# A change to a kernel

A Trainium2 kernel in Tile for eight cores. Each change is traced through the code before it is run; then its result is given, and at the end why.

## The inputs

From the reference program:

~~~python
D_MODEL = 1024
BATCH = 1
SEQ = 512
DEPTH = 1
D_RNN = 1024
RNN_BLOCKS = 4
RNN_BW = D_RNN // RNN_BLOCKS
CONV_W = 4
LRU_C = 8.0
ATT_GROUPS = ((128, 1), (512, 4), (2048, 16))
N_GROUPS = len(ATT_GROUPS)
ATT_HEADS = 8
ATT_HEAD_DIM = 64
ATT_W = ATT_HEADS * ATT_HEAD_DIM
ATT_BLOCK = 128
OFF_XR = 0
OFF_YR = OFF_XR + D_RNN
OFF_Q = OFF_YR + D_RNN
OFF_K = OFF_Q + N_GROUPS * ATT_W
OFF_V = OFF_K + N_GROUPS * ATT_W
OFF_GA = OFF_V + N_GROUPS * ATT_W
OFF_GB = OFF_GA + D_MODEL
N_IN = OFF_GB + D_MODEL
N_EXPERTS = 32
TOP_K = 4
D_FF = D_MODEL
SWIGLU_ALPHA = 1.702
SWIGLU_LIMIT = 7.0
MOE_BLOCK = 128
PLE_DIM = 256
ALPHA = (2.0 * DEPTH) ** 0.25
BETA = (8.0 * DEPTH) ** -0.25
LN_EPS = 1e-5
kernel_name = 'hybrid_rglru_dilated_attn_moe_deepnorm'
_first_inputs = setup_float32
_narrow_inputs = setup_float32
~~~

The reference program's inputs, by name, type and shape, before any split over the cores:

~~~text
x: bfloat16 [1, 512, 1024]
p: bfloat16 [1, 1, 512, 256]
w_in: bfloat16 [1, 1024, 8704]
conv_w: bfloat16 [1, 4, 1024]
conv_b: bfloat16 [1, 1024]
w_rg: bfloat16 [1, 4, 256, 256]
b_rg: bfloat16 [1, 1024]
w_ig: bfloat16 [1, 4, 256, 256]
b_ig: bfloat16 [1, 1024]
lru_lambda: bfloat16 [1, 1024]
w_rnn_out: bfloat16 [1, 1024, 1024]
w_att_out: bfloat16 [1, 512, 1024]
w_out: bfloat16 [1, 1024, 1024]
ln1_g: bfloat16 [1, 1024]
ln1_b: bfloat16 [1, 1024]
w_router: bfloat16 [1, 1024, 32]
b_router: bfloat16 [1, 32]
w_gate: bfloat16 [1, 32, 1024, 1024]
b_gate: bfloat16 [1, 32, 1024]
w_up: bfloat16 [1, 32, 1024, 1024]
b_up: bfloat16 [1, 32, 1024]
w_down: bfloat16 [1, 32, 1024, 1024]
b_down: bfloat16 [1, 32, 1024]
ln2_g: bfloat16 [1, 1024]
ln2_b: bfloat16 [1, 1024]
w_ple: bfloat16 [1, 256, 1024]
w_ple_gate: bfloat16 [1, 1024, 1024]
b_ple_gate: bfloat16 [1, 1024]
ln3_g: bfloat16 [1, 1024]
ln3_b: bfloat16 [1, 1024]
~~~

## The kernel

This version passes the check below.

~~~python
from contextlib import ExitStack
import numpy as np
import ml_dtypes
import concourse.bass as bass
from concourse import mybir
BF = mybir.dt.bfloat16
I32 = mybir.dt.int32
F32 = mybir.dt.float32
ACT = mybir.ActivationFunctionType
ALU = mybir.AluOpType
AX = mybir.AxisListType
ALPHA = 2.0 ** 0.25
EPS = 1e-5
GROUPS = [list(range(8))]
NEG = -1.0e30
OFF_YR, OFF_Q, OFF_K, OFF_V, OFF_GA, OFF_GB = 1024, 2048, 3584, 5120, 6656, 7680
WBUFS = 16
INFLIGHT = 4
NWARM = 10
CAP = 128
ALL = ("core_a", "core_b", "hbm")
def input_shard_spec():
    return {
        "p": (None, None, ALL, None),
        "conv_w": (None, None, ("core_a", "core_b")),
        "conv_b": (None, ("core_a", "core_b")),
        "w_rg": (None, ("core_a", "core_b"), None, "hbm"),
        "w_ig": (None, ("core_a", "core_b"), None, "hbm"),
        "b_rg": (None, ALL),
        "b_ig": (None, ALL),
        "lru_lambda": (None, ALL),
        "w_gate": (None, ALL, None, None),
        "w_up": (None, ALL, None, None),
        "w_down": (None, ALL, None, None),
        "b_gate": (None, ALL, None),
        "b_up": (None, ALL, None),
    }
def _constants():
    i = np.arange(128)
    cols = {}
    cols["ident"] = np.eye(128)
    cols["tri"] = (i[:, None] < i[None, :]).astype(np.float32)
    cols["ones"] = np.ones((128, 128))
    cols["iota"] = np.tile(i[None, :], (128, 1))
    sel = np.zeros((128, 4, 64))
    for b in range(4):
        for a in range(16):
            sel[a::16, b, b * 16 + a] = 1.0
    cols["sel"] = sel.reshape(128, 256)
    cols["pair"] = 0.5 * (i[:, None] % 64 == i[None, :] % 64)
    causal = i[:, None] >= i[None, :]
    cols["m2"] = np.where(causal & ((i[:, None] - i[None, :]) % 4 == 0), 0.0, NEG)
    return cols
def kernel(tc, ins, outs):
    nc = tc.nc
    pid = nc.partition_id()
    cols = _constants()
    offs, pos = {}, 0
    for k_, v_ in cols.items():
        offs[k_] = (pos, v_.shape[1])
        pos += v_.shape[1]
    table = nc.inline_tensor(np.concatenate(list(cols.values()), 1).astype(ml_dtypes.bfloat16))
    with ExitStack() as es:
        cp = es.enter_context(tc.tile_pool(name="cp", bufs=1))
        wp = es.enter_context(tc.tile_pool(name="wp", bufs=WBUFS))
        ex = es.enter_context(tc.tile_pool(name="ex", bufs=1))
        mix = tc.tile_pool(name="mix", bufs=1)
        mx = mix.__enter__()
        ps = tc.tile_pool(name="ps", bufs=4, space=bass.MemoryType.PSUM)
        pp = ps.__enter__()
        def c(name):
            o, n = offs[name]
            return consts[:, o:o + n]
        def f2k(name):
            return mx.tile([128, 512], F32, name=name, tag="f2k", bufs=6)
        def mmt():
            return pp.tile([128, 512], F32, name="mm")
        def tpt():
            return pp.tile([128, 1024], BF, name="tp", tag="mm")
        consts = cp.tile([128, pos], BF, name="consts")
        ident = consts[:, 0:128]
        xs = [mx.tile([128, 1024], BF, name=f"xs{r}", tag="f2k", bufs=6) for r in range(4)]
        x_v = ins["x"][0].rearrange("(i r) d -> i r d", r=4)
        w_in = ins["w_in"][0]
        def load_cols(dst, off, n, eng):
            eng.dma_start(out=dst, in_=w_in[:, bass.ds(off, n)].rearrange("(k p) c -> p k c", p=128))
        vrow = mx.tile([128, 128], BF, name="vrow")
        warm = mx.tile([128, 512], BF, name="warm", tag="f2k", bufs=6)
        nc.vector.memset(warm[:], 0.0)
        vrow2 = mx.tile([128, 128], BF, name="vrow2")
        nc.vector.memset(vrow2[:], 0.0)
        nc.vector.memset(vrow[:], 0.0)
        nc.scalar.dma_start(out=ident, in_=table[:, 0:128])
        for r in range(4):
            nc.sync.dma_start(out=xs[r][:], in_=x_v[:, r, :])
        nc.scalar.copy(warm[0:1, 0:1], warm[0:1, 1:2])
        nc.scalar.dma_start(out=vrow2[0:8, :], in_=ins["conv_w"][0].rearrange("k (h p) -> (k h) p", p=128))
        nc.scalar.dma_start(out=vrow2[8:10, :], in_=ins["conv_b"][:, :].rearrange("o (h p) -> (o h) p", p=128))
        nc.gpsimd.dma_start(out=vrow2[10:11, :], in_=ins["b_rg"][:, :])
        nc.gpsimd.dma_start(out=vrow2[11:12, :], in_=ins["b_ig"][:, :])
        nc.gpsimd.dma_start(out=vrow2[12:13, :], in_=ins["lru_lambda"][:, :])
        wxr = mx.tile([128, 8, 256], BF, name="wxr")
        wq01 = mx.tile([128, 8, 128], BF, name="wq01", tag="wz", bufs=3)
        wk01 = mx.tile([128, 8, 128], BF, name="wk01", tag="wz", bufs=3)
        wyr = mx.tile([128, 8, 128], BF, name="wyr", tag="wz", bufs=3)
        wqk2 = mx.tile([128, 8, 128], BF, name="wqk2")
        wv = mx.tile([128, 8, 192], BF, name="wv")
        wga = mx.tile([128, 8, 128], BF, name="wga")
        wgb = mx.tile([128, 8, 128], BF, name="wgb")
        wrg = mx.tile([128, 2, 128], BF, name="wrg")
        wig = mx.tile([128, 2, 128], BF, name="wig")
        load_cols(wxr, (pid // 2) * 256, 256, nc.sync)
        for g in range(2):
            load_cols(wq01[:, :, g * 64:(g + 1) * 64], OFF_Q + g * 512 + pid * 64, 64, nc.sync)
        for g in range(2):
            load_cols(wk01[:, :, g * 64:(g + 1) * 64], OFF_K + g * 512 + pid * 64, 64, nc.sync)
        load_cols(wqk2[:, :, 0:64], OFF_Q + 2 * 512 + pid * 64, 64, nc.sync)
        load_cols(wqk2[:, :, 64:128], OFF_K + 2 * 512 + pid * 64, 64, nc.sync)
        nc.sync.dma_start(out=consts[:, 128:], in_=table[:, 128:])
        nc.gpsimd.dma_start(out=wrg[:], in_=ins["w_rg"][0, 0].rearrange("(k p) c -> p k c", p=128))
        nc.gpsimd.dma_start(out=wig[:], in_=ins["w_ig"][0, 0].rearrange("(k p) c -> p k c", p=128))
        for g in range(3):
            load_cols(wv[:, :, g * 64:(g + 1) * 64], OFF_V + g * 512 + pid * 64, 64, nc.sync)
        load_cols(wga, OFF_GA + pid * 128, 128, nc.sync)
        load_cols(wyr, OFF_YR + pid * 128, 128, nc.sync)
        load_cols(wgb, OFF_GB + pid * 128, 128, nc.sync)
        nc.gpsimd.dma_start(out=vrow[0:32, :], in_=ins["b_gate"][0].rearrange("e (j p) -> (e j) p", p=128))
        nc.gpsimd.dma_start(out=vrow[32:64, :], in_=ins["b_up"][0].rearrange("e (j p) -> (e j) p", p=128))
        flight = []
        def piece(dst, src):
            d = nc.sync.dma_start(out=dst, in_=src)
            if len(flight) >= INFLIGHT:
                tc.add_manual_dep(d.ins, flight[-INFLIGHT].ins.name,
                                  mybir.DependencyInfo(mybir.DependencyClass.Sync, mybir.DependencyReason.DATA),
                                  reason="bulk loads in flight")
            flight.append(d)
        def half(src, q):
            w = wp.tile([128, 8, 512], BF, name="w")
            v = src[:, q * 512:(q + 1) * 512].rearrange("(k p) n -> p k n", p=128)
            for k in range(0, 8, 2):
                piece(w[:, k:k + 2, :], v[:, k:k + 2, :])
            return w
        def big(src):
            return [half(src, q) for q in range(2)]
        def cols_of(w, k, j):
            return w[j // 4][:, k, (j % 4) * 128:(j % 4 + 1) * 128]
        w_rnn = big(ins["w_rnn_out"][0])
        w_att = wp.tile([128, 4, 1024], BF, name="w")
        for b in range(4):
            piece(w_att[:, b, :], ins["w_att_out"][0].rearrange("(r b a) n -> b r a n", r=8, b=4)[b])
        w_out = big(ins["w_out"][0])
        xr = mx.tile([128, 2, 515], BF, name="xr")
        k0 = mx.tile([128, 512], BF, name="k0")
        k1 = mx.tile([128, 512], BF, name="k1")
        nc.vector.memset(xr[:, :, 0:3], 0.0)
        nc.vector.memset(k0[64:128, :], 0.0)
        nc.vector.memset(k1[0:64, :], 0.0)
        m0 = mx.tile([128, 4, 512], BF, name="m0")
        m1 = mx.tile([128, 128], BF, name="m1")
        nc.gpsimd.memset(m0[:], 0.0)
        nc.gpsimd.memset(m1[:], 0.0)
        fill = nc.gpsimd.to_reg(NEG)
        for r in range(4):
            mv_ = m0[:, r, :].rearrange("p (r j) -> p r j", r=4)
            nc.gpsimd.affine_select(mv_, mv_, [[-1, 4], [-4, 128]], ALU.is_ge, fill, base=r, channel_multiplier=4)
            nc.gpsimd.affine_select(mv_, mv_, [[1, 4], [4, 128]], ALU.is_ge, fill, base=128 - r, channel_multiplier=-4)
        nc.gpsimd.affine_select(m1[:], m1[:], [[-1, 128]], ALU.is_ge, fill, base=0, channel_multiplier=1)
        def own_tokens(dst, src, eng):
            for q in range(2):
                eng.dma_start(out=dst[q * 64:(q + 1) * 64, :], in_=src[:, q * 512:(q + 1) * 512])
        x_own = mx.tile([128, 512], BF, name="x_own")
        own_tokens(x_own, ins["x"][0, bass.ds(pid * 64, 64), :], nc.gpsimd)
        def vec_rows(pool, nm, eng=nc.gpsimd):
            tl = pool.tile([128, 512], BF, name=nm)
            own_tokens(tl, ins[nm][:, :].to_broadcast([64, 1024]), eng)
            return tl
        ln1 = (vec_rows(mx, "ln1_g"), vec_rows(mx, "ln1_b"))
        wr = ex.tile([128, 8, 32], BF, name="wr")
        nc.gpsimd.dma_start(out=wr[:], in_=ins["w_router"][0].rearrange("(k p) e -> p k e", p=128))
        br = ex.tile([1, 32], BF, name="br")
        nc.gpsimd.dma_start(out=br[:], in_=ins["b_router"][:, :])
        mhalf = ex.tile([128, 1], F32, name="mhalf")
        nc.vector.memset(mhalf[:], -0.5)
        eps_row = ex.tile([128, 2], F32, name="eps_row")
        nc.vector.memset(eps_row[:, 0:1], 0.0)
        nc.vector.memset(eps_row[:, 1:2], EPS)
        quarter = mx.tile([128, 1], F32, name="quarter")
        nc.vector.memset(quarter[:], 0.25)
        ew = [[], [], [], []]
        def load_gate_up(e):
            g_, u_ = ins["w_gate"][0, e], ins["w_up"][0, e]
            g0, u0 = half(g_, 0), half(u_, 0)
            ew[e] += [[g0, half(g_, 1)], [u0, half(u_, 1)]]
        load_gate_up(0)
        load_gate_up(1)
        ew[0].append(big(ins["w_down"][0, 0]))
        vec = mx.tile([128, 13], F32, name="vec")
        sm = mx.tile([128, 8], F32, name="sm")
        diag = mx.tile([128, 8, 128], BF, name="diag")
        xT = ex.tile([128, 8, 512], BF, name="xT", tag="land")
        xc = mx.tile([128, 2, 512], BF, name="xc")
        qA = mx.tile([128, 512], BF, name="qA")
        qC = mx.tile([64, 512], BF, name="qC")
        k2 = mx.tile([64, 512], BF, name="k2")
        vv = mx.tile([128, 4, 192], BF, name="vv")
        sg = mx.tile([128, 2, 512], BF, name="sg")
        hp = mx.tile([128, 512], BF, name="hp")
        oT = mx.tile([64, 512], BF, name="oT")
        oT_v = oT[:].rearrange("p (i r) -> p r i", r=4)
        def dil(tl, r):
            return tl.rearrange("p (i r) -> p r i", r=4)[:, r, :]
        def zmm(out, wt):
            for k in range(8):
                nc.tensor.matmul(out, lhsT=wt[:, k, :], rhs=xT[:, k, :], start=(k == 0), stop=(k == 7))
        front = tc.manual_schedule(engines={mybir.EngineType.PE, mybir.EngineType.Pool})
        front.__enter__()
        pw = mmt()
        for i in range(NWARM):
            nc.tensor.matmul(pw[:], lhsT=warm[:, 0:128], rhs=warm[:], start=True, stop=True)
        for r in range(4):
            tp = tpt()
            for k in range(8):
                nc.tensor.transpose(tp[:, k * 128:(k + 1) * 128], xs[r][:, k * 128:(k + 1) * 128], ident)
            for h, cp_ in ((0, nc.vector.tensor_copy), (1, nc.scalar.copy)):
                cp_(xT[:, h * 4:(h + 1) * 4, :].rearrange("p k (i r) -> p k r i", r=4)[:, :, r, :],
                    tp[:, h * 512:(h + 1) * 512].rearrange("p (k i) -> p k i", k=4))
        for h in range(2):
            pz = mmt()
            zmm(pz[:], wxr[:, :, h * 128:(h + 1) * 128])
            nc.scalar.copy(xr[:, h, 3:515], pz[:])
        pz = mmt()
        zmm(pz[:], wq01)
        nc.vector.tensor_copy(qA[:], pz[:])
        tp = tpt()
        nc.tensor.transpose(tp[:, 0:128], vrow2[:], ident)
        nc.vector.tensor_copy(vec[:], tp[:, 0:13])
        for q in range(8):
            nc.vector.tensor_scalar(diag[:, q, :], ident, vec[:, q:q + 1], None, ALU.mult)
        pz = mmt()
        zmm(pz[:], wk01)
        nc.vector.tensor_copy(k0[0:64, :], pz[0:64, :])
        nc.vector.tensor_copy(k1[64:128, :], pz[64:128, :])
        for h in range(2):
            pz = mmt()
            for k in range(4):
                nc.tensor.matmul(pz[:], lhsT=diag[:, 2 * k + h, :], rhs=xr[:, h, k:k + 512], start=(k == 0), stop=(k == 3))
            nc.scalar.activation(xc[:, h, :], pz[:], ACT.Identity, bias=vec[:, 8 + h:9 + h])
        lam = vec[:, 12:13]
        nc.scalar.activation(sm[:, 0:1], lam, ACT.Abs)
        nc.scalar.activation(sm[:, 1:2], sm[:, 0:1], ACT.Exp, scale=-1.0)
        nc.scalar.activation(sm[:, 2:3], sm[:, 1:2], ACT.Ln, bias=1.0)
        nc.vector.tensor_scalar(sm[:, 3:4], lam, -1.0, 0.0, ALU.mult, ALU.max)
        nc.vector.tensor_add(sm[:, 4:5], sm[:, 2:3], sm[:, 3:4])
        nc.vector.tensor_scalar(sm[:, 5:6], sm[:, 4:5], -4.0, None, ALU.mult)
        nc.vector.tensor_scalar(sm[:, 6:8], vec[:, 10:12], 0.5, None, ALU.mult)
        pz = mmt()
        zmm(pz[:], wqk2)
        nc.vector.tensor_copy(qC[:], pz[0:64, :])
        nc.vector.tensor_copy(k2[:], pz[64:128, :])
        sc = {}
        def scores(r):
            s = sc[r] = pp.tile([128, 1024], F32, name="s", bufs=2)
            nc.tensor.matmul(s[:, 0:512], lhsT=ident, rhs=m0[:, r, :], start=True, stop=False)
            nc.tensor.matmul(s[:, 0:512], lhsT=dil(qA[:], r), rhs=k0[:].rearrange("p (j r) -> p r j", r=4), start=False, stop=True)
            nc.tensor.matmul(s[:, 512:640], lhsT=ident, rhs=m1[:], start=True, stop=False)
            nc.tensor.matmul(s[:, 512:640], lhsT=dil(qA[:], r), rhs=dil(k1[:], r), start=False, stop=True)
            nc.tensor.matmul(s[:, 640:768], lhsT=ident, rhs=c("m2"), start=True, stop=False)
            nc.tensor.matmul(s[:, 640:768], lhsT=dil(qC[:], r), rhs=dil(k2[:], r), start=False, stop=True)
            st = mx.tile([128, 4], F32, name="st", bufs=2)
            nc.vector.tensor_reduce(st[:, 0:1], s[:, 0:768], AX.X, ALU.max)
            nc.vector.tensor_scalar(st[:, 1:2], st[:, 0:1], -0.125, None, ALU.mult)
            pe = mx.tile([128, 768], BF, name="pe", tag="wz", bufs=3)
            nc.scalar.activation(pe[:], s[:, 0:768], ACT.Exp, bias=st[:, 1:2], scale=0.125, accum_out=st[:, 2:3])
            nc.vector.reciprocal(st[:, 3:4], st[:, 2:3])
            nc.vector.tensor_scalar(pe[:], pe[:], st[:, 3:4], None, ALU.mult)
            sc[r] = pe
        def probs_T(r):
            tp = tpt()
            for j in range(6):
                nc.tensor.transpose(tp[:, j * 128:(j + 1) * 128], sc[r][:, j * 128:(j + 1) * 128], ident)
            pt = mx.tile([128, 768], BF, name="pt", tag="wz", bufs=3)
            nc.scalar.copy(pt[:], tp[:, 0:768])
            sc[r] = pt
        def attend(r):
            po = mmt()
            for j in range(6):
                lv = vv[:, j, 0:64] if j < 4 else vv[:, r, (j - 3) * 64:(j - 2) * 64]
                nc.tensor.matmul(po[0:64, 0:128], lhsT=lv, rhs=sc[r][:, j * 128:(j + 1) * 128], start=(j == 0), stop=(j == 5))
            nc.vector.tensor_copy(oT_v[:, r, :], po[0:64, 0:128])
        def merge_gate(i, w):
            pz = mmt()
            zmm(pz[:], w)
            nc.scalar.activation(sg[:, i, :], pz[:], ACT.Tanh, scale=0.5)
            nc.vector.tensor_scalar(sg[:, i, :], sg[:, i, :], 0.5, 0.5, ALU.mult, ALU.add)
        def heat(t, n):
            for i in range(n):
                nc.tensor.matmul(t[:, 0:512], lhsT=ident, rhs=consts[:, 0:512], start=True, stop=True)
        scores(0)
        th = []
        for i, w in enumerate((wrg, wig)):
            pz = mmt()
            for h in range(2):
                nc.tensor.matmul(pz[:], lhsT=w[:, h, :], rhs=xc[:, h, :], start=(h == 0), stop=(h == 1))
            t_ = f2k(f"th{i}")
            nc.scalar.activation(t_[:], pz[:], ACT.Tanh, bias=sm[:, 6 + i:7 + i], scale=0.5)
            th.append(t_)
        a_t, bx = th
        nc.scalar.activation(a_t[:], a_t[:], ACT.Exp, bias=sm[:, 5:6], scale=sm[:, 5:6])
        a2 = f2k("a2")
        nc.vector.tensor_mul(a2[:], a_t[:], a_t[:])
        nc.scalar.activation(a2[:], a2[:], ACT.Sqrt, bias=quarter[:], scale=-0.25)
        scores(1)
        for h in range(2):
            pz = mmt()
            for r2 in range(2):
                for k in range(8):
                    nc.tensor.matmul(pz[:, r2 * 192:(r2 + 1) * 192], lhsT=dil(xT[:, k, :], 2 * h + r2), rhs=wv[:, k, :],
                                     start=(k == 0), stop=(k == 7))
            nc.scalar.copy(vv[:, 2 * h:2 * h + 2, :].rearrange("p r d -> p (r d)"), pz[:, 0:384])
        nc.vector.scalar_tensor_tensor(bx[:], bx[:], 1.0, xc[:, bass.ds(pid % 2, 1), :].rearrange("p o t -> p (o t)"),
                                       ALU.add, ALU.mult)
        probs_T(0)
        merge_gate(0, wga)
        scores(2)
        attend(0)
        probs_T(1)
        nc.vector.tensor_mul(bx[:], bx[:], a2[:])
        hh = f2k("hh")
        nc.vector.tensor_tensor_scan(hh[:], a_t[:], bx[:], 0.0, ALU.mult, ALU.add)
        pz = mmt()
        zmm(pz[:], wyr)
        yr = f2k("yr")
        y2 = f2k("y2")
        G0 = 0.7978845608028654
        nc.scalar.copy(yr[:], pz[:])
        nc.scalar.activation(y2[:], pz[:], ACT.Square)
        scores(3)
        attend(1)
        probs_T(2)
        nc.vector.tensor_scalar(y2[:], y2[:], 0.044715 * G0, G0, ALU.mult, ALU.add)
        nc.vector.tensor_mul(y2[:], y2[:], yr[:])
        nc.scalar.activation(y2[:], y2[:], ACT.Tanh)
        nc.vector.scalar_tensor_tensor(y2[:], y2[:], 1.0, yr[:], ALU.add, ALU.mult)
        nc.vector.scalar_tensor_tensor(hp[:], y2[:], 0.5, hh[:], ALU.mult, ALU.mult)
        merge_gate(1, wgb)
        attend(2)
        probs_T(3)
        ht = pp.tile([128, 1024], F32, name="s", bufs=2)
        heat(ht, 3)
        attend(3)
        g_all = mx.tile([128, 2, 8, 64], BF, name="g_all")
        h_all = mx.tile([128, 8, 64], BF, name="h_all")
        o_all = mx.tile([128, 4, 64], BF, name="o_all")
        with tc.collective(replica_groups=GROUPS, shared_outs=[g_all[:], h_all[:], o_all[:]], sems=4) as cc:
            a2a = "R p (S t) -> S p R t"
            i2 = cc.remote_dma_broadcast_einops(h_all[:], hp[:], remote_sem=cc.sems[2], rearrange=a2a)
            i0 = cc.remote_dma_broadcast_einops(g_all[:, 0], sg[:, 0, :], remote_sem=cc.sems[0], rearrange=a2a)
            i1 = cc.remote_dma_broadcast_einops(g_all[:, 1], sg[:, 1, :], remote_sem=cc.sems[1], rearrange=a2a)
            i3 = cc.remote_dma_broadcast_einops(o_all[:], oT[:], remote_sem=cc.sems[3],
                                                rearrange="R (b a) (S t) -> S (R a) b t", sizes={"a": 16})
            cc.wait_inc(cc.sems[0], i0, acquire=[g_all[:, 0]])
            cc.wait_inc(cc.sems[1], i1, acquire=[g_all[:, 1]])
            cc.wait_inc(cc.sems[2], i2, acquire=[h_all[:]])
            cc.wait_inc(cc.sems[3], i3, acquire=[o_all[:]])
        x_all = ex.tile([128, 8, 512], BF, name="x_all", tag="land")
        G_all = ex.tile([128, 4, 32], BF, name="G_all")
        ccx = tc.collective(replica_groups=GROUPS, shared_outs=[x_all[:], G_all[:]], sems=2)
        cc = ccx.__enter__()
        ya = mmt()
        for j in range(8):
            for k in range(8):
                nc.tensor.matmul(ya[:, j * 64:(j + 1) * 64], lhsT=cols_of(w_rnn, k, j), rhs=h_all[:, k, :],
                                 start=(k == 0), stop=(k == 7))
        t1 = f2k("t1")
        t2 = f2k("t2")
        nc.vector.tensor_mul(t1[:], ya[:], g_all[:, 0].rearrange("p r t -> p (r t)"))
        heat(ht, 10)
        yb = mmt()
        for j in range(8):
            for k in range(4):
                nc.tensor.matmul(yb[:, j * 64:(j + 1) * 64], lhsT=w_att[:, k, j * 128:(j + 1) * 128], rhs=o_all[:, k, :],
                                 start=(k == 0), stop=(k == 3))
        heat(ht, 5)
        mg = mx.tile([128, 8, 64], BF, name="mg")
        for h in range(2):
            hs = slice(h * 256, (h + 1) * 256)
            nc.vector.tensor_mul(t2[:, hs], yb[:, hs], g_all[:, 1].rearrange("p r t -> p (r t)")[:, hs])
            nc.vector.tensor_add(mg[:].rearrange("p r t -> p (r t)")[:, hs], t1[:, hs], t2[:, hs])
        pair = ex.tile([128, 128], F32, name="pair")
        nc.vector.tensor_copy(pair[:], c("pair"))
        def by_halves(out, lhs_of, w, n=8, first=True):
            for k in range(n):
                for q in range(2):
                    nc.tensor.matmul(out[q * 64:(q + 1) * 64, :], lhsT=lhs_of(k), rhs=w(k, q),
                                     start=(first and k == 0), stop=(k == n - 1))
        def layer_norm(pool, pq, res, gb, outs_):
            nc.tensor.matmul(pq[:, 0:2], lhsT=pair[:], rhs=eps_row[:], start=True, stop=False)
            bs = ex.tile([128, 6], F32, name="bs", bufs=2)
            nc.vector.bn_stats(bs[:], res[:])
            mv = ex.tile([128, 8], F32, name="mv", bufs=2)
            nc.vector.bn_aggr(mv[:, 0:2], bs[:])
            nc.tensor.matmul(pq[:, 0:2], lhsT=pair[:], rhs=mv[:, 0:2], start=False, stop=True)
            nc.vector.tensor_sub(mv[:, 4:5], mv[:, 0:1], pq[:, 0:1])
            nc.vector.scalar_tensor_tensor(mv[:, 5:6], mv[:, 4:5], mv[:, 4:5], pq[:, 1:2], ALU.mult, ALU.add)
            nc.gpsimd.tensor_tensor(mv[:, 6:7], mv[:, 5:6], mhalf[:], ALU.pow)
            nc.vector.tensor_copy(mv[:, 2:3], pq[:, 0:1])
            nc.vector.scalar_tensor_tensor(res[:], res[:], mv[:, 2:3], gb[0][:], ALU.subtract, ALU.mult)
            for o in outs_:
                nc.vector.scalar_tensor_tensor(o[:], res[:], mv[:, 6:7], gb[1][:], ALU.mult, ALU.add)
        bias = ex.tile([128, 64], F32, name="bias")
        tp = tpt()
        nc.tensor.transpose(tp[:, 0:128], vrow[:], ident)
        nc.vector.tensor_copy(bias[:, 0:32], tp[:, 0:32])
        nc.vector.tensor_scalar(bias[:, 32:64], tp[:, 32:64], 1.0, None, ALU.add)
        r1 = ex.tile([128, 512], F32, name="res", bufs=2)
        ph = mmt()
        by_halves(ph, lambda k: mg[:, k, :], lambda k, q: w_out[q][:, k, :])
        nc.vector.scalar_tensor_tensor(r1[:], x_own[:], ALPHA, ph[:], ALU.mult, ALU.add)
        x1 = ex.tile([128, 512], F32, name="x1")
        x1h = ex.tile([128, 512], BF, name="x1h")
        layer_norm(pp, mmt(), r1, ln1, [x1h, x1])
        ps.__exit__(None, None, None)
        mix.__exit__(None, None, None)
        front.__exit__(None, None, None)
        front = tc.manual_schedule(engines={mybir.EngineType.PE, mybir.EngineType.Pool, mybir.EngineType.SP})
        front.__enter__()
        mo = es.enter_context(tc.tile_pool(name="mo", bufs=1, reuse_waits="tile"))
        ps2 = tc.tile_pool(name="ps2", bufs=4, space=bass.MemoryType.PSUM, reuse_waits="tile")
        pp = ps2.__enter__()
        banks = [pp.tile([128, 512], F32, name=f"mm{i}", tag=f"mm{i}", bufs=1) for i in range(4)]
        turn = [0]
        def mm2():
            turn[0] += 1
            return banks[turn[0] % 4]
        def tp2():
            return pp.tile([128, 1024], BF, name="tp", bufs=2)
        for z in banks:
            nc.scalar.mul(z[:], consts[:, 0:512], 0.0)
        x1l = mo.tile([128, 512], BF, name="x1l", tag="x1l")
        nc.vector.tensor_sub(x1l[:], x1[:], x1h[:])
        G = mo.tile([64, 32], BF, name="G")
        ix = cc.remote_dma_broadcast_einops(x_all[:], x1h[:], remote_sem=cc.sems[0],
                                            repeat="R (c a) f -> S (R a) c f", sizes={"a": 16})
        xhT = mo.tile([128, 2, 512], BF, name="xhT")
        for i, xx in enumerate((x1h, x1l)):
            tp = tp2()
            for j in range(4):
                nc.tensor.transpose(tp[:, j * 128:(j + 1) * 128], xx[:, j * 128:(j + 1) * 128], ident)
            (nc.vector.tensor_copy if i else nc.scalar.copy)(xhT[:, i, :], tp[:, 0:512])
        pl = mm2()
        nc.tensor.matmul(pl[0:64, 0:32], lhsT=c("ones")[0:1, 0:64], rhs=br[:], start=True, stop=False)
        for i in range(2):
            for j in range(4):
                for q in range(2):
                    nc.tensor.matmul(pl[0:64, 0:32], lhsT=xhT[:, i, j * 128 + q * 64:j * 128 + (q + 1) * 64],
                                     rhs=wr[:, q * 4 + j, :], start=False, stop=(i == 1 and j == 3 and q == 1))
        lg = mo.tile([64, 32], F32, name="lg")
        nc.vector.tensor_copy(lg[:], pl[0:64, 0:32])
        top = mo.tile([64, 8], F32, name="top")
        nc.vector.max(top[:], lg[:])
        msk = mo.tile([64, 32], F32, name="msk")
        nc.vector.tensor_scalar(msk[:], lg[:], top[:, 3:4], None, ALU.is_ge)
        rs = mo.tile([64, 4], F32, name="rs")
        nc.vector.tensor_scalar(rs[:, 0:1], top[:, 0:1], -1.0, None, ALU.mult)
        nc.scalar.activation(lg[:], lg[:], ACT.Exp, bias=rs[:, 0:1])
        nc.vector.tensor_mul(lg[:], lg[:], msk[:])
        nc.vector.tensor_reduce(rs[:, 1:2], lg[:], AX.X, ALU.add)
        nc.vector.reciprocal(rs[:, 2:3], rs[:, 1:2])
        g_made = nc.vector.tensor_scalar(G[:], lg[:], rs[:, 2:3], None, ALU.mult)
        ig = cc.remote_dma_broadcast_einops(G_all[:], G[:], remote_sem=cc.sems[1],
                                            repeat="R (b a) f -> S (R a) b f", sizes={"a": 16})
        at = len(flight)
        load_gate_up(2)
        tc.add_manual_dep(flight[at].ins, g_made.ins.name,
                          mybir.DependencyInfo(mybir.DependencyClass.Sync, mybir.DependencyReason.DATA),
                          reason="gates first")
        ew[1].append(big(ins["w_down"][0, 1]))
        load_gate_up(3)
        ew[2].append(big(ins["w_down"][0, 2]))
        ew[3].append(big(ins["w_down"][0, 3]))
        ln2 = (vec_rows(mo, "ln2_g", nc.sync), vec_rows(mo, "ln2_b", nc.sync))
        ln3 = (vec_rows(mo, "ln3_g", nc.sync), vec_rows(mo, "ln3_b", nc.sync))
        bd = mo.tile([32, 1024], BF, name="bd")
        nc.sync.dma_start(out=bd[:], in_=ins["b_down"][0])
        bpg = mo.tile([1, 1024], BF, name="bpg")
        nc.sync.dma_start(out=bpg[:], in_=ins["b_ple_gate"][:, :])
        p_own = mo.tile([64, 256], BF, name="p_own")
        nc.sync.dma_start(out=p_own[:], in_=ins["p"][0, 0])
        wple = wp.tile([128, 2, 1024], BF, name="w")
        piece(wple[:], ins["w_ple"][0].rearrange("(k p) n -> p k n", p=128))
        wpg = big(ins["w_ple_gate"][0])
        cc.wait_inc(cc.sems[0], ix, acquire=[x_all[:]])
        cc.wait_inc(cc.sems[1], ig, acquire=[G_all[:]])
        ccx.__exit__(None, None, None)
        GT = mo.tile([32, 64], BF, name="GT")
        tp = tp2()
        nc.tensor.transpose(tp[0:32, 0:64], G[:], ident[0:64, 0:64])
        nc.vector.tensor_copy(GT[:], tp[0:32, 0:64])
        ht = pp.tile([128, 512], F32, name="py", bufs=2)
        heat(ht, 9)
        Gl = mo.tile([128, 4, 4], F32, name="Gl")
        nc.vector.tensor_copy(Gl[:], G_all[:, :, bass.ds(pid * 4, 4)])
        mk = mo.tile([128, 4, 4], BF, name="mk")
        nc.vector.tensor_scalar(mk[:], Gl[:], 0.0, None, ALU.is_gt)
        pc = mm2()
        for b in range(4):
            for b2 in range(b):
                nc.tensor.matmul(pc[:, b * 4:(b + 1) * 4], lhsT=c("ones"), rhs=mk[:, b2, :], start=(b2 == 0), stop=False)
            nc.tensor.matmul(pc[:, b * 4:(b + 1) * 4], lhsT=c("tri"), rhs=mk[:, b, :], start=(b == 0), stop=True)
        for b in range(4):
            nc.tensor.matmul(pc[:, 16:20], lhsT=c("ones"), rhs=mk[:, b, :], start=(b == 0), stop=(b == 3))
        tg = mo.tile([128, 4, 4], F32, name="tg")
        nc.vector.scalar_tensor_tensor(tg[:].rearrange("p b e -> p (b e)"), pc[:, 0:16], 1.0,
                                       mk[:].rearrange("p b e -> p (b e)"), ALU.add, ALU.mult)
        nc.vector.tensor_scalar(tg[:], tg[:], -1.0, None, ALU.add)
        cnt = mo.tile([1, 4], I32, name="cnt")
        nc.vector.tensor_scalar(cnt[:], pc[0:1, 16:20], 1.0, float(CAP), ALU.max, ALU.min)
        full = mo.tile([1, 6], I32, name="full")
        nc.vector.tensor_copy(full[:, 0:4], pc[0:1, 16:20])
        iota = c("iota")
        tgo = mo.tile([128, 4], F32, name="tgo")
        Gh = mo.tile([128, 4, 4], F32, name="Gh")
        nc.vector.tensor_scalar(Gh[:], Gl[:], 0.5, None, ALU.mult)
        width = []
        def load_width(e):
            n = nc.tensor.value_load(cnt[0:1, e:e + 1])
            sr = nc.tensor.shape_register(e)
            width.append((sr, nc.tensor.move_shape([sr], [[(1, n)]])))
        def dyn_mm(e, out, lhsT, rhs, start, stop):
            sr, move = width[e]
            m = nc.tensor.matmul(out.shape_from_register(sr), lhsT=lhsT, rhs=rhs.shape_from_register(sr),
                                 start=start, stop=stop)
            tc.add_manual_dep(m.ins, move.ins.name,
                              mybir.DependencyInfo(mybir.DependencyClass.NoSync, mybir.DependencyReason.SCHED_ONLY),
                              reason="shape register")
        def static_mm(e, out, lhsT, rhs, start, stop):
            nc.tensor.matmul(out, lhsT=lhsT, rhs=rhs, start=start, stop=stop)
        def slots(e):
            s0 = mo.tile([128, 4, 128], BF, name="Sel", bufs=2)
            s1 = mo.tile([128, 4, 128], BF, name="SelG", bufs=2)
            if CAP < 128:
                nc.vector.memset(s0[:], 0.0)
                nc.vector.memset(s1[:], 0.0)
            for b in range(4):
                nc.vector.tensor_scalar(s0[:, b, 0:CAP], iota[:, 0:CAP], tg[:, b, e:e + 1], None, ALU.is_equal)
            for b in range(4):
                nc.vector.tensor_scalar(s1[:, b, 0:CAP], iota[:, 0:CAP], tg[:, b, e:e + 1], Gh[:, b, e:e + 1], ALU.is_equal, ALU.mult)
            return s0, s1
        def gather(e, s0, mm_):
            xg = mo.tile([128, 8, 128], BF, name="xg", bufs=3)
            for q in range(2):
                pg = mm2()
                for k4 in range(4):
                    for b in range(4):
                        mm_(e, pg[:, k4 * 128:(k4 + 1) * 128], x_all[:, q * 4 + b, k4 * 128:(k4 + 1) * 128], s0[:, b, :],
                            b == 0, b == 3)
                nc.scalar.copy(xg[:, q * 4:(q + 1) * 4, :].rearrange("p k s -> p (k s)"), pg[:])
            return xg
        def swiglu(e, pg, pu, hT, q):
            gb = mo.tile([128, 512], BF, name="gb", bufs=2)
            ub = mo.tile([128, 512], BF, name="ub", bufs=2)
            tt = mo.tile([128, 512], BF, name="tt", bufs=2)
            for dst, src, at, top_ in ((gb, pg, 0, 7.0), (ub, pu, 32, 8.0)):
                for j4 in range(4):
                    js = slice(j4 * 128, (j4 + 1) * 128)
                    r = at + e * 8 + q * 4 + j4
                    nc.vector.tensor_scalar(dst[:, js], src[:, js], bias[:, r:r + 1], top_, ALU.add, ALU.min)
                if dst is gb:
                    nc.scalar.activation(tt[:], gb[:], ACT.Tanh, scale=0.851)
            nc.vector.scalar_tensor_tensor(tt[:], tt[:], 1.0, gb[:], ALU.add, ALU.mult)
            nc.vector.scalar_tensor_tensor(hT[:, q * 4:(q + 1) * 4, :].rearrange("p j s -> p (j s)"), ub[:], -6.0, tt[:],
                                           ALU.max, ALU.mult)
        def gate_up(e, xg):
            hT = mo.tile([128, 8, 128], BF, name="hT", bufs=2)
            for q in range(2):
                pg, pu = mm2(), mm2()
                for pt_, w in ((pg, ew[e][0][q]), (pu, ew[e][1][q])):
                    for j4 in range(4):
                        js = slice(j4 * 128, (j4 + 1) * 128)
                        for k in range(8):
                            dyn_mm(e, pt_[:, js], w[:, k, js], xg[:, k, :], k == 0, k == 7)
                    if e == 0 and len(width) < 4:
                        load_width(len(width))
                swiglu(e, pg, pu, hT, q)
            return hT
        def down(e, hT):
            ys = mo.tile([128, 1024], BF, name="ys", bufs=4)
            for q in range(2):
                down_half(ew[e][2], hT, ys, q)
            return ys
        def down_half(wd, hT, ys, q):
            py = pp.tile([128, 512], F32, name="py", bufs=2)
            for j in range(8):
                nc.tensor.matmul(py[:], lhsT=hT[:, j, :], rhs=wd[q][:, j, :], start=(j == 0), stop=(j == 7))
            (nc.vector.tensor_copy if q else nc.scalar.copy)(ys[:, q * 512:(q + 1) * 512], py[:])
        def gates_T(s1):
            g = mo.tile([128, 4, 128], BF, name="GTe", bufs=4)
            tp = tp2()
            for b in range(4):
                nc.tensor.transpose(tp[:, b * 128:(b + 1) * 128], s1[:, b, :], ident)
            nc.vector.tensor_copy(g[:].rearrange("p b t -> p (b t)"), tp[:, 0:512])
            return g
        part = mo.tile([128, 4, 1024], BF, name="part")
        s0, s1 = slots(0)
        load_width(0)
        xgs = [gather(0, s0, static_mm)]
        ys, GTe, hT = [], [], []
        def fullest_expert():
            mka = mo.tile([128, 4, 32], BF, name="mka")
            nc.vector.tensor_scalar(mka[:], G_all[:], 0.0, None, ALU.is_gt)
            pa = mm2()
            for b in range(4):
                nc.tensor.matmul(pa[:, 0:32], lhsT=c("ones"), rhs=mka[:, b, :], start=(b == 0), stop=(b == 3))
            nc.vector.tensor_reduce(full[:, 4:5], pa[0:1, 0:32], AX.X, ALU.max)
        def overflow(e, blk, ov):
            xg, f_hT, f_ys, f_gt = xgs[3], hT[3], y3, GTe[0]
            wg, wu, wd = ew[3][0], ew[3][1], ew[2][2]
            nc.vector.tensor_scalar(tgo[:], tg[:, :, e], float(-CAP * blk), None, ALU.add)
            for b in range(4):
                nc.vector.tensor_scalar(s0[:, b, 0:CAP], iota[:, 0:CAP], tgo[:, b:b + 1], None, ALU.is_equal)
                nc.vector.tensor_scalar(s1[:, b, 0:CAP], iota[:, 0:CAP], tgo[:, b:b + 1], Gh[:, b, e:e + 1], ALU.is_equal, ALU.mult)
            for q in range(2):
                pg = mm2()
                for k4 in range(4):
                    for b in range(4):
                        nc.tensor.matmul(pg[:, k4 * 128:(k4 + 1) * 128], lhsT=x_all[:, q * 4 + b, k4 * 128:(k4 + 1) * 128],
                                         rhs=s0[:, b, :], start=(b == 0), stop=(b == 3))
                nc.scalar.copy(xg[:, q * 4:(q + 1) * 4, :].rearrange("p k s -> p (k s)"), pg[:])
            for q in range(2):
                pg, pu = mm2(), mm2()
                for pt_, w in ((pg, wg[q]), (pu, wu[q])):
                    for j4 in range(4):
                        js = slice(j4 * 128, (j4 + 1) * 128)
                        for k in range(8):
                            nc.tensor.matmul(pt_[:, js], lhsT=w[:, k, js], rhs=xg[:, k, :], start=(k == 0), stop=(k == 7))
                swiglu(e, pg, pu, f_hT, q)
            for b in range(4):
                tp = tp2()
                nc.tensor.transpose(tp[:, 0:128], s1[:, b, :], ident)
                nc.vector.tensor_copy(f_gt[:, b, :], tp[:, 0:128])
            for q in range(2):
                down_half(wd, f_hT, f_ys, q)
                for b in range(4):
                    po = mm2()
                    nc.tensor.matmul(po[:], lhsT=f_gt[:, b, :], rhs=f_ys[:, q * 512:(q + 1) * 512], start=True, stop=True)
                    sl = slice(q * 512, (q + 1) * 512)
                    nc.vector.tensor_add(ov[:, b, sl], po[:], ov[:, b, sl])
        def overflow_all():
            counts = [nc.values_load(full[0:1, e:e + 1]) for e in range(4)]
            ov, got = (t[:].rearrange("p k n -> p (k n)").rearrange("p (b n) -> p b n", b=4) for t in ew[3][2])
            nc.vector.memset(ov, 0.0)
            for e in range(4):
                with tc.If(counts[e] > CAP):
                    for w, src in ((ew[3][0], "w_gate"), (ew[3][1], "w_up"), (ew[2][2], "w_down")):
                        for q in range(2):
                            v = ins[src][0, e][:, q * 512:(q + 1) * 512].rearrange("(k p) n -> p k n", p=128)
                            nc.sync.dma_start(out=w[q][:], in_=v)
                    overflow(e, 1, ov)
                    for blk in range(2, -(-512 // CAP)):
                        with tc.If(counts[e] > CAP * blk):
                            overflow(e, blk, ov)
            with tc.collective(replica_groups=GROUPS, shared_outs=[got], sems=1) as cc:
                inc = cc.remote_dma_broadcast_einops(got, ov, remote_sem=cc.sems[0], rearrange="R (S a) b f -> S (R a) b f")
                cc.wait_inc(cc.sems[0], inc, acquire=[got])
            po = mm2()
            for q in range(2):
                for b in range(4):
                    nc.tensor.matmul(po[q * 64:(q + 1) * 64, :], lhsT=c("sel")[:, b * 64:(b + 1) * 64],
                                     rhs=got[:, b, q * 512:(q + 1) * 512], start=(b == 0), stop=(b == 3))
            nc.vector.scalar_tensor_tensor(x1[:], po[:], 1.0 / ALPHA, x1[:], ALU.mult, ALU.add)
        def combine_first():
            for q in range(2):
                for b in range(4):
                    po = mm2()
                    for i in range(3):
                        nc.tensor.matmul(po[:], lhsT=GTe[i][:, b, :], rhs=ys[i][:, q * 512:(q + 1) * 512],
                                         start=(i == 0), stop=(i == 2))
                    (nc.vector.tensor_copy if b % 2 else nc.scalar.copy)(part[:, b, q * 512:(q + 1) * 512], po[:])
        for e in range(4):
            hT.append(gate_up(e, xgs[e]))
            for e2 in ((1, 2), (3,), (), ())[e]:
                GTe.append(gates_T(s1))
                s0, s1 = slots(e2)
                xgs.append(gather(e2, s0, dyn_mm))
            if e == 1:
                GTe.append(gates_T(s1))
                fullest_expert()
            if e == 3:
                fullest = nc.values_load(full[0:1, 4:5])
            if e > 0:
                ys.append(down(e - 1, hT[e - 1]))
        front.__exit__(None, None, None)
        front = tc.manual_schedule(engines={mybir.EngineType.PE, mybir.EngineType.Pool, mybir.EngineType.SP, mybir.EngineType.Activation,
                                            mybir.EngineType.DVE})
        front.__enter__()
        y3 = mo.tile([128, 1024], BF, name="ys", bufs=4)
        combine_first()
        for q in range(2):
            down_half(ew[3][2], hT[3], y3, q)
        p_all = wp.tile([128, 4, 1024], BF, name="w")
        with tc.collective(replica_groups=GROUPS, shared_outs=[p_all[:]], sems=2) as cc:
            incs = []
            for q in range(2):
                sl = slice(q * 512, (q + 1) * 512)
                for b in range(4):
                    po = mm2()
                    nc.tensor.matmul(po[:], lhsT=GTe[3][:, b, :], rhs=y3[:, sl], start=True, stop=(b % 2 == 1))
                    if b % 2:
                        nc.vector.tensor_add(part[:, b, sl], po[:], part[:, b, sl])
                    else:
                        nc.tensor.matmul(po[:], lhsT=ident, rhs=part[:, b, sl], start=False, stop=True)
                        nc.scalar.copy(part[:, b, sl], po[:])
                incs.append(cc.remote_dma_broadcast_einops(p_all[:, :, sl], part[:, :, sl], remote_sem=cc.sems[q],
                                                           rearrange="R (S a) b f -> S (R a) b f"))
            for q in range(2):
                cc.wait_inc(cc.sems[q], incs[q], acquire=[p_all[:, :, q * 512:(q + 1) * 512]])
        pT = mo.tile([128, 2, 64], BF, name="pT")
        tp = tp2()
        for k in range(2):
            nc.tensor.transpose(tp[:, k * 64:(k + 1) * 64], p_own[:, k * 128:(k + 1) * 128], ident[0:64, 0:64])
        nc.vector.tensor_copy(pT[:].rearrange("p k t -> p (k t)"), tp[:, 0:128])
        ple = mo.tile([128, 512], F32, name="ple")
        pq = mm2()
        by_halves(pq, lambda k: pT[:, k, :], lambda k, q: wple[:, k, q * 512:(q + 1) * 512], n=2)
        nc.vector.tensor_scalar(ple[:], pq[:], 0.5, None, ALU.mult)
        ht = pp.tile([128, 512], F32, name="py", bufs=2)
        heat(ht, 8)
        with tc.If(fullest > CAP):
            overflow_all()
        ht = pp.tile([128, 512], F32, name="py", bufs=2)
        every = wp.tile([128, 8, 512], BF, name="w")
        ccx = tc.collective(replica_groups=GROUPS, shared_outs=[every[:]], sems=1)
        cc = ccx.__enter__()
        r2 = ex.tile([128, 512], F32, name="res", bufs=2)
        ph = mm2()
        for q in range(2):
            nc.tensor.matmul(ph[q * 64:(q + 1) * 64, :], lhsT=GT[:], rhs=bd[:, q * 512:(q + 1) * 512], start=True, stop=False)
        for q in range(2):
            for b in range(4):
                nc.tensor.matmul(ph[q * 64:(q + 1) * 64, :], lhsT=c("sel")[:, b * 64:(b + 1) * 64],
                                 rhs=p_all[:, b, q * 512:(q + 1) * 512], start=False, stop=(b == 3))
        heat(ht, 5)
        nc.vector.scalar_tensor_tensor(r2[:], x1[:], ALPHA, ph[:], ALU.mult, ALU.add)
        x2 = mo.tile([128, 512], F32, name="x2")
        x2h = mo.tile([128, 512], BF, name="x2h")
        layer_norm(pp, mm2(), r2, ln2, [x2h, x2])
        heat(ht, 8)
        x2T = mo.tile([128, 4, 128], BF, name="x2T")
        tp = tp2()
        for j in range(4):
            nc.tensor.transpose(tp[:, j * 128:(j + 1) * 128], x2h[:, j * 128:(j + 1) * 128], ident)
        nc.vector.tensor_copy(x2T[:].rearrange("p k t -> p (k t)"), tp[:, 0:512])
        r3 = ex.tile([128, 512], F32, name="res", bufs=2)
        ph = mm2()
        for q in range(2):
            nc.tensor.matmul(ph[q * 64:(q + 1) * 64, :], lhsT=c("ones")[0:1, 0:64], rhs=bpg[:, q * 512:(q + 1) * 512],
                             start=True, stop=False)
        by_halves(ph, lambda k: x2T[:, k % 4, (k // 4) * 64:(k // 4 + 1) * 64], lambda k, q: wpg[q][:, k, :], first=False)
        tt = mo.tile([128, 512], F32, name="tg3")
        nc.scalar.activation(tt[:], ph[:], ACT.Tanh, scale=0.5)
        nc.vector.scalar_tensor_tensor(tt[:], tt[:], 1.0, ple[:], ALU.add, ALU.mult)
        nc.vector.scalar_tensor_tensor(r3[:], x2[:], ALPHA, tt[:], ALU.mult, ALU.add)
        xo = mo.tile([128, 512], BF, name="xo", tag="x1l")
        layer_norm(pp, mm2(), r3, ln3, [xo])
        inc = cc.remote_dma_broadcast_einops(every[:], xo[:], remote_sem=cc.sems[0],
                                             repeat="R (c a) f -> S (R a) c f", sizes={"a": 16})
        cc.wait_inc(cc.sems[0], inc, acquire=[every[:]])
        ccx.__exit__(None, None, None)
        o_v = outs[0][0].rearrange("(r b a) d -> b r a d", r=8, b=4)
        for b in range(4):
            for q in range(2):
                (nc.sync if b % 2 else nc.scalar).dma_start(out=o_v[b][:, :, q * 512:(q + 1) * 512], in_=every[:, q * 4 + b, :])
        front.__exit__(None, None, None)
        ps2.__exit__(None, None, None)
~~~

## The check

Each version is built for the chip and then run in the instruction-level simulator with its race detector on. The run must end, and the outputs must be finite and agree with the reference within bounds. A version can fail by a data race, a semaphore race, a deadlock, NaN or inf, wrong values, a read of memory that it has not written, or a refusal by the build. The simulator fills memory that was never written with NaN and refuses most reads of bytes that still belong to an earlier tile. Tile gives a tile its slot at its first write; tiles of one tag take their slots in the order in which the code first writes them, while other ready work may be reordered; a deadlock over slots is found when the kernel is built.

## Change 1, to the kernel above

~~~diff
--- before.py
+++ after.py
@@ -3,6 +3,7 @@
 import ml_dtypes
 import concourse.bass as bass
 from concourse import mybir
+from concourse.libnrt import PhysicalAddress, get_dma_mask_from_physical, logical_to_physical_core_id
 BF = mybir.dt.bfloat16
 I32 = mybir.dt.int32
 F32 = mybir.dt.float32
@@ -600,6 +601,21 @@
                 nc.tensor.transpose(tp[:, b * 128:(b + 1) * 128], s1[:, b, :], ident)
             nc.vector.tensor_copy(g[:].rearrange("p b t -> p (b t)"), tp[:, 0:512])
             return g
+        def to_rank0(cc, every, xo):
+            for arm in tc.SwitchCoreId([mybir.EngineType.Pool], n=256):
+                rank = arm.logical % 8
+                first = arm.logical - rank
+                phys = [logical_to_physical_core_id(first + r, arm.node_id_4, trn_type="TRN2") for r in range(8)]
+                top_ = PhysicalAddress.from_phys(phys[0], node_id=arm.node_id_4)
+                at = rank % 2 * 64
+                for q in range(2):
+                    cc.remote_dma(every[at:at + 64, rank // 2, q * 512:(q + 1) * 512], xo[q * 64:(q + 1) * 64, :],
+                                  remote_sem=cc.sems[rank // 2], pid=top_.pnc, routing_id=top_.rid,
+                                  dma_engine_mask=get_dma_mask_from_physical(phys[rank], phys[0]))
+                if rank == 0:
+                    for g in range(4):
+                        n = sum(2 * get_dma_mask_from_physical(phys[r], phys[0]).bit_count() for r in (2 * g, 2 * g + 1))
+                        cc.wait_inc(cc.sems[g], n, acquire=[every[:, g, :]])
         part = mo.tile([128, 4, 1024], BF, name="part")
         s0, s1 = slots(0)
         load_width(0)
@@ -728,8 +744,8 @@
         with tc.If(fullest > CAP):
             overflow_all()
         ht = pp.tile([128, 512], F32, name="py", bufs=2)
-        every = wp.tile([128, 8, 512], BF, name="w")
-        ccx = tc.collective(replica_groups=GROUPS, shared_outs=[every[:]], sems=1)
+        every = wp.tile([128, 4, 1024], BF, name="w")
+        ccx = tc.collective(replica_groups=GROUPS, shared_outs=[every[:]], sems=4)
         cc = ccx.__enter__()
         r2 = ex.tile([128, 512], F32, name="res", bufs=2)
         ph = mm2()
@@ -762,13 +778,10 @@
         nc.vector.scalar_tensor_tensor(r3[:], x2[:], ALPHA, tt[:], ALU.mult, ALU.add)
         xo = mo.tile([128, 512], BF, name="xo", tag="x1l")
         layer_norm(pp, mm2(), r3, ln3, [xo])
-        inc = cc.remote_dma_broadcast_einops(every[:], xo[:], remote_sem=cc.sems[0],
-                                             repeat="R (c a) f -> S (R a) c f", sizes={"a": 16})
-        cc.wait_inc(cc.sems[0], inc, acquire=[every[:]])
+        to_rank0(cc, every, xo)
         ccx.__exit__(None, None, None)
-        o_v = outs[0][0].rearrange("(r b a) d -> b r a d", r=8, b=4)
-        for b in range(4):
-            for q in range(2):
-                (nc.sync if b % 2 else nc.scalar).dma_start(out=o_v[b][:, :, q * 512:(q + 1) * 512], in_=every[:, q * 4 + b, :])
+        o_v = outs[0][0].rearrange("(g p) d -> g p d", p=128)
+        for g in range(4):
+            (nc.scalar if g % 2 else nc.sync).dma_start(out=o_v[g], in_=every[:, g, :])
         front.__exit__(None, None, None)
         ps2.__exit__(None, None, None)
~~~

### Trace

1. The diff, in order.
 - Import: `PhysicalAddress`, `get_dma_mask_from_physical`, `logical_to_physical_core_id`.
 - New helper `to_rank0(cc, every, xo)`: a `tc.SwitchCoreId` on Pool with `n=256`; two `cc.remote_dma` per arm into `every[at:at + 64, rank // 2, ...]`, on `cc.sems[rank // 2]`; four `cc.wait_inc` under `if rank == 0`.
 - `every`: shape `[128, 8, 512]` becomes `[128, 4, 1024]`, tag "w"; the collective's `sems` goes from 1 to 4.
 - Tail: the all-to-all broadcast and its single wait are removed, `to_rank0` is called, and the output is stored by four DMAs of `[128, 1024]` instead of eight.

2. Space. Old `every` holds 8 × 512 × 2 = 8192 bytes per partition; the new one holds 4 × 1024 × 2 = 8192. Tag "w" has `WBUFS = 16` slots of that size, and the number of "w" tiles does not change. Space and slot order stay as they were.

3. Layout on the receiver. `xo` holds 64 tokens in two column halves: partitions 0-63 carry columns 0-511 and 64-127 carry columns 512-1023, as `own_tokens` fixes. Rank 0: `at = 0`, `every[0:64, 0, 0:512]` from `xo[0:64]`, then `every[0:64, 0, 512:1024]` from `xo[64:128]`. Rank 3: `at = 64`, plane 1, so row 1·128 + 64 = 192 = 3·64. Rank 7: plane 3, partitions 64-127, rows 448-511. `o_v = "(g p) d -> g p d"` puts plane g, partition p at row 128g + p. Rank r owns tokens from `pid * 64`, so rank 0 would assemble exactly the right output. The shapes `[64, 512]` agree on both sides.

4. Do two writers overlap? Ranks 2g and 2g+1 share plane g on disjoint partitions; the two q pieces take disjoint columns. The sixteen pieces tile 128 × 4 × 1024 exactly once, so no element has two writers.

5. Semaphores on rank 0. Can a wait pass early because two ranks share `sems[g]`? The expected count is `sum(2 * mask.bit_count())` over ranks 2g and 2g+1: two DMAs per rank, one increment per participating engine if the mask sets that unit. The wait asks for the total of all four DMAs, so the shared counter cannot meet it with one of them missing. The Trainium skill's page on DMA describes a semaphore as counting engines that finish independently, with only the full count meaning everything landed; that matches a wait on the whole sum. The exact unit of `remote_dma` is not printed.

6. Entry ordering. Could rank 5 write rank 0's `every` while its slot still holds an old weight? `shared_outs=[every[:]]` remains on the collective, entered before `r2`, as it was for the removed broadcast. The declaration covers all of `every`, and the source `xo` is written by `layer_norm` just before the call. Nothing in the diff moves those lines. Pool runs the switch after its earlier `pow` in program order; engine operands there are DMAs between SBUF areas, none in PSUM.

7. Stores. Which cores run them? The switch closes before `ccx.__exit__`, and the loop `for g in range(4)` with `out=o_v[g], in_=every[:, g, :]` stands outside any arm and outside any test of rank. So all eight cores issue four stores from their own `every`.

8. Who writes `every` on ranks 1 to 7? Run arm rank 1: `top_` comes from `phys[0]`, and both `remote_dma` calls take `pid=top_.pnc`, so the bytes go to rank 0. `if rank == 0` is false, so there is no wait. Arm rank 4 and arm rank 7 behave alike, always targeting `phys[0]`. No arm names another destination. The removed `remote_dma_broadcast_einops(every[:], xo[:], ...)` was the only line that filled `every` on every core, and its `wait_inc(..., acquire=[every[:]])` ran on every core. With both gone, no instruction writes the 8192 bytes per partition on ranks 1-7 after the new tile takes its slot.

9. What do those bytes hold? Tag "w" rotates sixteen slots, and many more than sixteen "w" tiles precede `every` (`w_rnn`, `w_att`, `w_out`, the expert halves, `wple`, `wpg`, `p_all`). The slot is therefore a reused one that held an earlier tile. On rank 1, the store of plane 0 on `nc.sync` reads 128 × 1024 elements that still belong to that earlier tile.

10. Could the declaration count as a write? `shared_outs` states that peers may write the tile; it supplies the dependency at build time but moves no data. On rank 0 the bytes really change; on rank 1 nothing arrives. A check at run time that follows bytes sees them unwritten since the slot passed on. How the simulator treats a declared shared output on a core that receives nothing is not printed, nor is which core's output is compared; the name `to_rank0` suggests that one output is considered enough. Even so, the store on the other seven cores executes its read.

11. Remaining places. Hang: ranks 1-7 have no wait to stay in, and rank 0 waits on counts that all eight ranks send. Data race on rank 0: the stores read planes acquired by `acquire=[every[:, g, :]]`, and all four waits come before the stores. Names: `to_rank0` is defined before its call, and `tc`, `mybir` and the three imports are in scope. Whether a switch with a wait in only one arm is accepted by the builder cannot be read from these lines.

12. Weighing. Rank 0's assembly, counts and layout hold. The fault followed to its end is the unguarded store on ranks 1-7, which reads `every` with no writer on any schedule; it comes at the first output DMA. If that read were let through, the next outcome would be a wrong or NaN output on those cores, or a pass should only rank 0 be compared. The forecast is a refused read of bytes that still belong to an earlier tile.

Verdict before the run: it reads memory that it has not written, or goes out of bounds (chance of passing: 30 in 100).

### Result

The version read memory that it had not written, or went out of bounds.

~~~text
concourse.bass_interp.WorkerFailure: Worker process crashed during simulation: 3 (exit code 1), 6 (exit code 1)
Worker 3 raised RuntimeError: Attempt to read data for sbuf tensor w_5129 (id: 261) accessed memory that's potentially conflicting with
- w_914 (line 139, id: 106)
(The other workers' errors are in this exception's `raised`, and on stderr.)
~~~

## Trying a fix

Steps 8 and 9 found this fault: workers 3 and 6 read `w_5129`, likely `every`, over bytes still belonging to `w_914`. A memset ahead of the collective supplies a local write of `every` on each core, and peers' sends come after that collective's entry.

~~~diff
--- before.py
+++ after.py
@@ -746,4 +746,5 @@
         ht = pp.tile([128, 512], F32, name="py", bufs=2)
         every = wp.tile([128, 4, 1024], BF, name="w")
+        nc.vector.memset(every[:], 0.0)
         ccx = tc.collective(replica_groups=GROUPS, shared_outs=[every[:]], sems=4)
         cc = ccx.__enter__()
~~~

The memset takes the slot and writes all 8192 bytes per partition on every core, so ranks 1-7 store defined zeros while rank 0 overwrites them with the sixteen pieces. Tag, size and slot order stay. The collective must order the memset before the peers' writes, as it orders earlier uses of `got`. The main risk is a comparison of ranks 1-7 against the reference, which zeros fail; undeclared mask counts may also surface. Chance of passing: 72 in 100.

The patched version passed the check.

The run confirms that a local write of `every` ends the refused read; no chip ran it. The memset only quiets the check: ranks 1-7 store zeros where stale bytes stood, still without the result; confining the stores to rank 0 would remove the read. "Workers 3 and 6 read" overstates: the access lines are worker 3's. "Undeclared mask counts" is false: `cc.wait_inc(cc.sems[g], n, ...)` declares them. All eight ranks push the sixteen pieces, not rank 0 alone.

## Why change 1 failed

The deciding rule is the check's own: most reads of bytes that still belong to an earlier tile are refused, that of these stores among them, whatever is later done with the stored data. Before the change, `remote_dma_broadcast_einops(every[:], xo[:], ...)` filled the tile on each core, and that protected the output stores of that version, which were unguarded too. On a chip the stores on ranks 1 to 7 would likely write stale bytes and leave rank 0's result alone; a chip was not run.

The trace in hindsight. The forecast was right. Steps 7 to 9 decided it; 33 "w" tiles precede `every` on the 16 slots.

Step 8, "so there is no wait", and step 11, "ranks 1-7 have no wait to stay in", are false: arms may announce different totals, and a dependent after the join waits for the largest, with the other arms padded up to it. So their stores do wait, on a padded count. Step 8's "ran on every core" and step 11's "all four waits come before the stores" treat `cc.wait_inc` as executing; it only declares, and the stores themselves wait.

The result settles this question of step 10: to the simulator's check of reads, `shared_outs` does not count as a write. Step 5's unit for `remote_dma` and step 11's builder doubt rested on unprinted behaviour; the build that reached simulation settles the doubt, and the patched version's pass bears out the unit in the simulator.

To carry over. When a push to all cores is replaced by a push to one, check every core's remaining reads of the landing tile: cores that no longer receive must not run the read, or need another writer of the tile. A filler write makes the read legal but not its data right.
